# A change to a kernel

A Trainium2 kernel in Tile. Each change is traced through the code before it is run; then its result is given, and at the end why.

## The inputs

From the reference program:

~~~python
D_MODEL = 1024
BATCH = 1
SEQ = 256
DEPTH = 1
N_HEADS = 16
HEAD_DIM = 64
ATTN_WIDTH = N_HEADS * HEAD_DIM
MOBA_BLOCK = 256
MOBA_TOPK = 3
MOBA_QBLOCK = 32
SSD_EXPAND = 2
SSD_INNER = SSD_EXPAND * D_MODEL
SSD_HEAD_DIM = 64
SSD_HEADS = SSD_INNER // SSD_HEAD_DIM
SSD_GROUPS = 8
SSD_STATE = 128
SSD_CONV = 4
SSD_CHUNK = 256
SSD_GN = SSD_GROUPS * SSD_STATE
SSD_CONV_CH = SSD_INNER + 2 * SSD_GN
PEER_HEADS = 8
PEER_NKEYS = 128
PEER_EXPERTS = PEER_NKEYS * PEER_NKEYS
PEER_QDIM = 256
PEER_TOPK = 16
PEER_TBLOCK = 128
N_BRANCH = 2
EPS = 1e-6
IN_COLS = 3 * ATTN_WIDTH + SSD_INNER + SSD_CONV_CH + SSD_HEADS + N_BRANCH * D_MODEL
DEPTH_2 = 2
GRID_W = 64
CTX_LEN = 256
NA_HEADS = 8
NA_HEAD_DIM = 64
NA_WIDTH = NA_HEADS * NA_HEAD_DIM
NA_KH = 8
NA_KW = 16
HG_HEADS = 4
HG_KEY_DIM = 128
HG_VAL_DIM = 128
HG_KEY = HG_HEADS * HG_KEY_DIM
HG_VAL = HG_HEADS * HG_VAL_DIM
HG_CHUNK = 32
D_FF = 2816
CONV_W = 3
N_EVEN = (DEPTH_2 + 1) // 2
N_ODD = DEPTH_2 // 2
def setup_inputs(seed=0):
    out = dict(first_inputs(seed))
    for name, value in second_inputs(seed + 1).items():
        if name != "x":
            out[name + "_2"] = value
    return out
def setup_inputs(seed=0):
    import zlib
    import numpy as np
    out = dict(_drawn_inputs(seed))
    spreads = {}
    factors = {'norm1_g': 2.905,
     'q_norm_g': 8.0,
     'k_norm_g': 8.0,
     'conv_b': 3.471,
     'ssd_norm_g': 4.97,
     'norm2_g': 8.0,
     'ctx_2': 2.689,
     'norm_mix_w_2': 5.177,
     'norm_ffn_w_2': 6.795,
     'na_rpb_2': 8.0,
     'hg_lb_logits_2': 8.0,
     'hg_norm_w_2': 8.0,
     'od_conv_b_2': 64.0,
     'ffn_conv_b_2': 8.0,
     'final_norm_w_2': 8.149,
     'd_skip': 3.729}
    for name, (base, spread) in spreads.items():
        noise = np.random.default_rng([zlib.crc32(name.encode()), seed]).standard_normal(out[name].shape)
        drawn = base * np.exp(spread * noise) if base else spread * noise
        out[name] = __import__('jax').numpy.asarray(drawn.astype(out[name].dtype))
    for name, factor in factors.items():
        out[name] = (out[name] * factor).astype(out[name].dtype)
    return out
~~~

## The kernel

This version passes the check below. Parts that the changes do not touch are left out, as marked.

~~~python
import itertools
from contextlib import ExitStack
import numpy as np
import concourse.bass as bass
from concourse import mybir
F32 = mybir.dt.float32
F32R = mybir.dt.float32r
BF = mybir.dt.bfloat16
I32 = mybir.dt.int32
U32 = mybir.dt.uint32
AF = mybir.ActivationFunctionType
OP = mybir.AluOpType
AX = mybir.AxisListType
D = 1024
T = 256
EPS = 1e-6
NEG = -1e30
FF = 2816
def constants():
# ... lines 20 to 24 left out
    same = (i[:, None] // 32) == (i[None, :] // 32)
# ... lines 26 to 38 left out
    c = dict(
        ident=np.eye(128, dtype=np.float32), alibi=alibi, causal=causal,
# ... lines 41 to 46 left out
def program(tc, I, out, C, taps=None, upto=99):
    nc = tc.nc
    taps = taps or {}
    V, S, G, P, Q = nc.vector, nc.scalar, nc.gpsimd, nc.tensor, nc.sync
# ... lines 51 to 54 left out
    cst = top.enter_context(tc.tile_pool(name="cst", bufs=1, reuse_waits="tile"))
    psp = top.enter_context(tc.tile_pool(name="psp", bufs=2, space=bass.MemoryType.PSUM))
    stream = top.enter_context(tc.tile_pool(name="stream", bufs=3, reuse_waits="tile"))
# ... lines 58 to 60 left out
        def tile(self, *a, **k):
            return self.pool.tile(*a, **k)
    wrk = _W()
    mm_tags = [("mm",), 0]
    def ps_mm(shape=(128, 256)):
        mm_tags[1] += 1
        tag = mm_tags[0][mm_tags[1] % len(mm_tags[0])]
        return psp.tile(list(shape), F32, name=tag, bufs=4 if tag == "acc" else 2)
    def ps_tr(shape):
        return psp.tile(list(shape), F32, name="tr", bufs=2)
    def ps_acc(shape=(128, 512)):
        return psp.tile(list(shape), F32, name="acc", bufs=4)
    x0 = I["x"].rearrange("b (n p) d -> p (b n) d", p=128)
    ident = cst.tile([128, 128], F32, name="ident")
# ... lines 75 to 94 left out
    def load_stage(i, eng):
        st = wrk.tile([128, 128], F32, name="t256", bufs=3)
# ... lines 97 to 105 left out
    def put_stage(i, st, n):
        pt = ps_tr((128, 128))
        P.transpose(pt[:, :n], st[:n, :], ident[:n, :n])
        V.tensor_copy(cols[:, starts[i]:starts[i] + n], pt[:, :n])
    def col(name, i=0, n=1):
        key, idx = name.rstrip("0123456789"), name[len(name.rstrip("0123456789")):]
        stride = {"cw": (32,), "ab": (48, 8), "nm": (8,), "nf": (8,), "fw": (66, 22), "fb": (22,), "ow": (8,),
                  "lb": (8,)}.get(key, ())
        if name in colpos:
            key, idx = name, ""
        p = colpos[key] + sum(int(d) * w for d, w in zip(idx, stride)) + i
        return cols[:, p:p + n]
# ... lines 118 to 120 left out
    def prepare_cols():
        for w, nm_ in enumerate(("c", "cc")):
            S.activation(csil[:, w], col(nm_, 0, 8), AF.Tanh, scale=0.5)
            V.scalar_tensor_tensor(csil[:, w], csil[:, w], 1.0, col(nm_, 0, 8), op0=OP.add, op1=OP.mult)
            V.tensor_scalar(csil[:, w], csil[:, w], 0.5, None, op0=OP.mult)
        V.tensor_scalar(col("cw", 0, 128), col("cw", 0, 128), 0.5, None, op0=OP.mult)
        V.tensor_scalar(col("cb", 0, 32), col("cb", 0, 32), 0.5, None, op0=OP.mult)
    rowed = {slot: nc.dram_tensor(f"row_{slot}", (8, 128), F32, kind="Internal").ap()
             for slot in (0, 2, 3, 5, 6, 8, 9, 11, 12, "s0", "s1", "s2", "s3", "s4")}
    msc = cst.tile([128, 5, 8], F32, name="msc")
    mods = cst.tile([128, 14, 8], F32, name="mods")
    def ada(l, chunks, width, raws, accs, prods):
        rawc, prodc, accc = itertools.cycle(raws), itertools.cycle(prods), itertools.cycle(accs)
        for j, dests in chunks:
            acc_ = [next(accc) for _ in dests]
            for k in range(8):
                for o in range(0, D, width):
                    raw = next(rawc)
                    Q.dma_start(raw, I["ada_w_2"][l, k * 128:(k + 1) * 128, j * D + o:j * D + o + width])
                    for (slot, w), a in zip(dests, acc_):
                        a = a[:, o:o + width]
                        if k == 0:
                            S.activation(a, raw, AF.Copy, scale=csil[:, w, k:k + 1])
                        else:
                            t = next(prodc)
# ... lines 146 to 151 stand in the diff
                    for c in range(4):
# ... lines 153 to 158 stand in the diff
            pt = ps_tr((8, 128))
            P.transpose(pt, src, ident)
            row8 = cst.tile([8, 128], F32, name="row8", bufs=2)
            V.tensor_copy(row8, pt)
            Q.dma_start(rowed[slot], row8)
    def row(dst, slot):
        Q.dma_start(dst, bass.AP(tensor=rowed[slot].tensor, offset=0, ap=[[0, 128], [1, D]]))
# ... lines 166 to 168 left out
    after = []
    def held():
        st = ExitStack()
        for ins in after:
            st.enter_context(tc.issue_after(ins.ins))
        return st
    def split(raw, hi, lo, weights=False):
        S.activation(hi, raw, AF.Copy)
        eng = V
        if weights and pool_every[0]:
            pool_every[1] += 1
            eng = V if pool_every[1] % pool_every[0] else G
        eng.tensor_tensor(lo, raw, hi.bitcast(F32), op=OP.subtract)
    def mm3(ps, a, b, start, stop):
        ah, al = a
        bh, bl = b
        P.matmul(ps, ah, bh, start=start, stop=False)
        P.matmul(ps, ah, bl, start=False, stop=False)
        P.matmul(ps, al, bh, start=False, stop=stop)
# ... lines 188 to 194 stand in the diff
        return pool.tile([128, 1024], F32 if kind == "wraw" else F32R, name=name, bufs=n)
    def unit(dram):
        raw = buf("wraw")
        if len(dram.shape) == 3:
            raw = raw[:, :dram.shape[1] * dram.shape[2]].rearrange("p (k c) -> p k c", k=dram.shape[1])
        Q.dma_start(raw, dram)
        return raw
    def hilo():
        return buf("whi"), buf("wlo")
    def load_up(W, c0, n=256):
        units = []
        for u in range(2):
            raw = unit(W[u * 512:u * 512 + 512, c0:c0 + n].rearrange("(k p) c -> p k c", p=128))
            hi, lo = (t[:, :4 * n].rearrange("p (k c) -> p k c", k=4) for t in hilo())
            with held():
                split(raw, hi, lo, True)
            units.append((hi, lo))
        return units
    def load_dn(W, k0, gate=None, n=2, bufs=()):
        units = []
        for u in range(n):
            raw = unit(W[(k0 + u) * 128:(k0 + u + 1) * 128])
            hi, lo = bufs[u] if u < len(bufs) else hilo()
            with held():
                if gate is not None:
                    G.tensor_tensor(raw, raw, gate, op=OP.mult)
                split(raw, hi, lo, gate is None)
            units.append((hi, lo))
        return units
    def up_T(units, cg, h, ps, k0=0, nk=8, start=True, stop=True):
        for k in range(nk):
            hi, lo = units[k // 4]
            cs = slice(cg * 128, cg * 128 + 128)
            mm3(ps, (hi[:, k % 4, cs], lo[:, k % 4, cs]), (h[0][:, k0 + k], h[1][:, k0 + k]),
                start and k == 0, stop and k == nk - 1)
    def up_N(units, tt, h, ps):
        for k in range(8):
            hi, lo = units[k // 4]
            ts = slice(tt * 128, tt * 128 + 128)
            mm3(ps, (h[0][:, k, ts], h[1][:, k, ts]), (hi[:, k % 4], lo[:, k % 4]), k == 0, k == 7)
    def down(units, hk, acc, start, stop, free=False, tts=(0, 1)):
        n = len(units)
        steps = [(tt, u, (0, 1)) for u in range(n) for tt in tts]
        if stop:
            steps = [(0, u, (0, 1)) for u in range(n)] + [(1, u, (hf,)) for hf in range(2) for u in range(n)]
        def emit():
            for tt, u, halves in steps:
                hi, lo = units[u]
                ts = slice(tt * 128, tt * 128 + 128)
                ah, al = hk[u][0][:, ts], hk[u][1][:, ts]
                st_, sp_ = start and u == 0, stop and u == n - 1
                for hf in halves:
                    fs = slice(hf * 512, hf * 512 + 512)
                    P.matmul(acc[tt][hf], ah, hi[:, fs], start=st_, stop=False, skip_group_check=free)
                    P.matmul(acc[tt][hf], ah, lo[:, fs], start=False, stop=False, skip_group_check=free)
                for hf in halves:
                    fs = slice(hf * 512, hf * 512 + 512)
                    P.matmul(acc[tt][hf], al, hi[:, fs], start=False, stop=sp_ and not free, skip_group_check=free)
        if stop:
            with tc.manual_schedule(engines={mybir.EngineType.PE}):
                emit()
        else:
            emit()
    def start_acc(acc, x, stop=False):
        for tt in range(2):
            for hf in range(2):
                P.matmul(acc[tt][hf], ident, x[:, tt, hf * 512:hf * 512 + 512], start=True, stop=stop)
    def new_acc():
        return [[ps_acc() for _ in range(2)] for _ in range(2)]
    def rsqrt(v, mul, add):
        n = v.shape[-1]
        V.tensor_scalar(v, v, mul, add, op0=OP.mult, op1=OP.add)
        t = wrk.tile([128, 2, n], F32, name=f"rq{n}")
        y = wrk.tile([128, n], F32, name=f"ry{n}")
        V.tensor_scalar(t[:, 0].bitcast(I32), v.bitcast(I32), 1, None, op0=OP.logical_shift_right)
        V.tensor_scalar(y.bitcast(I32), t[:, 0].bitcast(I32), -1.0, float(0x5F3759DF), op0=OP.mult, op1=OP.add)
        for it in range(3):
            V.scalar_tensor_tensor(t[:, 1], y, -0.5, y, op0=OP.mult, op1=OP.mult)
            V.tensor_tensor(t[:, 1], t[:, 1], v, op=OP.mult)
# ... lines 274 to 297 stand in the diff
                    P.transpose(pt[:, k], t[:, hf * 512 + k * 128:hf * 512 + k * 128 + 128], ident)
                ks = slice(4 * hf, 4 * hf + 4)
                last = [S.activation(h[0][:, ks, ts], pt, AF.Copy),
                        V.tensor_tensor(h[1][:, ks, ts], pt, h[0][:, ks, ts].bitcast(F32), op=OP.subtract)]
        after[:] = last
    def halves(x):
        return lambda tt, hf: x[:, tt, hf * 512:hf * 512 + 512]
    def nat_T(src, h, nchunk, scale=None):
        for c in range(nchunk):
            pt = ps_tr((128, 256))
            for tt in range(2):
                P.transpose(pt[:, tt * 128:tt * 128 + 128], src(tt, c), ident)
            if scale is None:
                S.activation(h[0][:, c], pt, AF.Copy)
                V.tensor_sub(h[1][:, c], pt, h[0][:, c].bitcast(F32))
            else:
                raw = wrk.tile([128, 256], F32, name="t256", bufs=3)
                S.activation(raw, pt, AF.Copy, scale=scale(c))
                V.tensor_copy(h[0][:, c], raw)
                V.tensor_sub(h[1][:, c], raw, h[0][:, c].bitcast(F32))
# ... lines 318 to 324 left out
    late = b1.enter_context(tc.tile_pool(name="late1", bufs=1, reuse_waits="tile"))
    mem = b1.enter_context(tc.tile_pool(name="mem1", bufs=1, reuse_waits="tile"))
    wrk.pool = b1.enter_context(tc.tile_pool(name="wrk1", bufs=2, reuse_waits="tile"))
    widen(b1.enter_context(tc.tile_pool(name="str1", bufs=1, reuse_waits="tile")), 2, 1)
    Win = I["w_in"][0]
    x = mem.tile([128, 4, D], F32, name="xs")
    warm(ones[:, 0:1])
    Q.dma_start(x[:, 0], x0[:, 0])
    nrow = x[:, 2]
    S.dma_start(nrow, bcast_row(I["norm1_g"], D))
    Q.dma_start(x[:, 1], x0[:, 1])
    st1, st2 = load_stage(0, S), load_stage(1, G)
    pool_every[0] = 3
    h1 = (mem.tile([128, 8, T], F32R, name="h1h"), mem.tile([128, 8, T], F32R, name="h1l"))
    norm_T(halves(x), h1, nrow)
    after.clear()
    tap("h1", h1[0].bitcast(F32))
    alibi = mem.tile([128, 384], F32, name="alibi")
    G.dma_start(alibi, C["alibi"])
    causf = wrk.tile([128, 128], F32, name="t256", bufs=3)
    G.dma_start(causf, C["causal"])
    caus = mem.tile([128, 128], BF, name="caus")
    V.tensor_copy(caus, causf)
    dtw = late.tile([128, 4 * D], F32, name="xdt")
    tri = dtw[:, 0:128]
    V.tensor_scalar(tri, causf, 1.0, 0.0, op0=OP.add, op1=OP.max)
    identb = mem.tile([128, 128], BF, name="identb")
    V.tensor_copy(identb, ident)
    self_ = wrk.tile([96, 32], F32, name="t256", bufs=3)
# ... lines 354 to 363 left out
    qkT = late.tile([128, 2, 8, T], F32, name="A16")
    vN = late.tile([128, 2, D], F32, name="B8")
    for which in range(2):
        qn = keep.tile([128, 2, D], F32, name="C8")
        r16 = wrk.tile([128, 2, 16], F32, name="r16")
        for pc in range(4):
            un = load_up(Win, which * D + pc * 256)
# ... lines 371 to 374 left out
                sq = wrk.tile([128, 256], F32, name="t256", bufs=3)
# ... lines 376 to 382 left out
        for tt in range(2):
# ... lines 384 to 393 left out
    for pc in range(4):
        un = load_up(Win, 2 * D + pc * 256)
        for tt in range(2):
# ... lines 397 to 402 left out
    def attention():
# ... lines 404 to 434 left out
        last = None
        for h in range(16):
            new = weights(h)
            if last:
                values(h - 1, *last)
            last = new
# ... lines 441 to 446 left out
    def dt_path():
        un = load_up(Win, 9 * D, 128)
        ps = ps_mm()
# ... lines 450 to 453 left out
        for tt in range(2):
# ... lines 455 to 459 left out
        S.activation(e, e, AF.Exp, scale=-1.0)
        V.tensor_scalar(z, z, 0.0, None, op0=OP.max)
        V.tensor_scalar(w2, e, 2.0, None, op0=OP.add)
        V.reciprocal(w2, w2)
        V.tensor_tensor(e, e, w2, op=OP.mult)
        V.tensor_tensor(w2, e, e, op=OP.mult)
# ... lines 466 to 469 left out
        V.tensor_tensor(p, p, e, op=OP.mult)
        V.scalar_tensor_tensor(flat(0), p, 2.0, z, op0=OP.mult, op1=OP.add)
# ... lines 472 to 475 left out
        pc = ps_tr((128, 64))
# ... lines 477 to 479 left out
        S.activation(flat(1), pc, AF.Copy, scale=-1.0)
        pt = ps_tr((32, T))
        for tt in range(2):
# ... lines 483 to 493 left out
    def conv_chunk(ps, ch):
        acc = wrk.tile([128, T], F32, name="cacc", bufs=3)
        S.activation(acc, ps, AF.Identity, scale=col("cw3", ch), bias=col("cb", ch))
# ... lines 497 to 504 left out
        for tt in range(2):
            P.transpose(pt[:, tt], acc[:, tt * 128:tt * 128 + 128], ident)
        th = wrk.tile([128, T], F32, name="t256", bufs=3).rearrange("p (t c) -> p t c", t=2)
# ... lines 508 to 510 left out
        for tt in range(2):
# ... lines 512 to 518 left out
    def conv_piece(pc):
        un = load_up(Win, 5 * D + pc * 256)
        for cg in range(2):
            ch = pc * 2 + cg
            ps = ps_mm()
            up_T(un, cg, h1, ps)
            acc = conv_chunk(ps, ch)
            if ch >= 16:
                th = wrk.tile([128, T], F32, name="t256", bufs=3)
# ... lines 528 to 532 left out
    def gate_piece(g, pc):
        un = load_up(Win, 9 * D + 32 + g * D + pc * 256)
        for cg in range(2):
# ... lines 536 to 538 left out
    def z_piece(pc):
        un = load_up(Win, 3 * D + pc * 256)
        for tt in range(2):
# ... lines 542 to 547 left out
    xdt = late.tile([128, 2, 2 * D], F32, name="xdt")
# ... lines 549 to 561 left out
    zN = late.tile([128, 2, 2 * D], F32, name="A16")
# ... lines 563 to 574 left out
        V.tensor_tensor(m, m, cbs, op=OP.mult)
# ... lines 576 to 582 left out
    def ssd_scan():
        yo = None
        for g in range(8):
# ... lines 586 to 596 left out
            for r in range(4):
                h = g * 4 + r
                new = decays(h, cbs)
# ... lines 600 to 605 left out
            if g % 2 == 1:
                fs = slice((g - 1) * 256, (g + 1) * 256)
                for tt in range(2):
                    V.tensor_tensor(xs[:, tt, fs], yo[tt], xs[:, tt, fs], op=OP.add)
                    V.tensor_tensor(xs[:, tt, fs], xs[:, tt, fs], zN[:, tt, fs], op=OP.mult)
                    ss = wrk.tile([128, 2], F32, name="ss2", bufs=4)
                    scr = wrk.tile([128, 256], F32, name="t256", bufs=3)
# ... lines 613 to 616 left out
                    for j in range(2):
                        js = slice((g - 1 + j) * 256, (g + j) * 256)
                        V.tensor_scalar(xs[:, tt, js], xs[:, tt, js], ss[:, j:j + 1], None, op0=OP.mult)
    Wao, Wso = I["w_attn_o"][0], I["w_ssd_o"][0]
    def branch_a(pc):
        un = load_up(Wao, pc * 256)
        for cg in range(2):
            c = pc * 2 + cg
            ps = ps_mm()
            up_T(un, cg, aT, ps)
            V.scalar_tensor_tensor(gT[:, 0, c], gT[:, 0, c], 1.0, ps, op0=OP.add, op1=OP.mult)
# ... lines 628 to 638 left out
    for pc in range(4):
# ... lines 640 to 645 left out
    tap("xdt", xdt)
# ... lines 647 to 649 left out
    yT = (late.tile([128, 16, T], F32R, name="xdt"), late.tile([128, 16, T], F32R, name="A16"))
    nat_T(lambda tt, c: xs[:, tt, c * 128:(c + 1) * 128], yT, 16, scale=lambda c: col("sg", c))
    mT = (late.tile([128, 8, T], F32R, name="aTh"), late.tile([128, 8, T], F32R, name="B8"))
    for pc in range(4):
        pss = [ps_mm(), ps_mm()]
        for kh in range(2):
            un = load_up(Wso[kh * D:(kh + 1) * D], pc * 256)
            for cg in range(2):
                up_T(un, cg, yT, pss[cg], k0=8 * kh, start=kh == 0, stop=kh == 1)
        for cg in range(2):
            c = pc * 2 + cg
            V.scalar_tensor_tensor(gT[:, 1, c], gT[:, 1, c], 1.0, pss[cg], op0=OP.add, op1=OP.mult)
            V.tensor_tensor(gT[:, 1, c], gT[:, 1, c], gT[:, 0, c], op=OP.add)
            V.tensor_copy(mT[0][:, c], gT[:, 1, c])
            V.tensor_sub(mT[1][:, c], gT[:, 1, c], mT[0][:, c].bitcast(F32))
    tap("mT", gT[:, 1])
    x1d = nc.dram_tensor("x1_scratch", (2, 128, D), F32, kind="Internal").ap()
    x = keep.tile([128, 2, D], F32, name="C8")
    Q.dma_start(x, x0)
# ... lines 669 to 679 stand in the diff
    half0 = ExitStack()
    A = [half0.enter_context(tc.tile_pool(name="half0", bufs=1, side="right", reuse_waits="tile")), big]
    A = [A[i].tile([128, 64, T], F32, name=f"A{i}") for i in range(2)]
    xh = (big.tile([128, 8, T], F32R, name="xnh"), big.tile([128, 8, T], F32R, name="xnl"))
    blk = lambda b: A[b // 64][:, b % 64]
# ... lines 685 to 689 left out
    for s_, nm in enumerate(("peer_keys1", "peer_keys2")):
        S.dma_start(kraw[:, s_], I[nm][0].rearrange("h k d -> k h d"))
    sl8 = flat(80, 12)
    nrow = sl8[:, 2 * D:3 * D]
    Q.dma_start(nrow, bcast_row(I["norm2_g"], D))
    norm_T(lambda tt, hf: acc[tt][hf], xh, nrow, scr=(sl8[:, 0:D], sl8[:, D:2 * D]), eps=4 * EPS)
    for tt in range(2):
        for hf in range(2):
            V.tensor_scalar(x[:, tt, hf * 512:hf * 512 + 512], acc[tt][hf], 0.5, None, op0=OP.mult)
        Q.dma_start(x1d[tt], x[:, tt])
    tap("x1", x)
    for h in range(8):
        pt = ps_tr((128, 256))
# ... lines 703 to 714 stand in the diff
            mm3(ps, (hi[:, ks], lo[:, ks]), (xh[0][:, k], xh[1][:, k]), k == 0, k == 7)
        qc = blk(62 + c % 2)
        S.activation(qc, ps, AF.Copy)
        pt = ps_tr((128, 256))
        for tt in range(2):
# ... lines 720 to 722 left out
    wk = keep.tile([128, 4 * D], BF, name="C8")
# ... lines 724 to 726 left out
    oas = itertools.cycle([wk[:, 2816:3840].rearrange("p (i t) -> p i t", t=8),
                           wrk.tile([128, 128, 8], BF, name="oa", bufs=1)])
# ... lines 729 to 731 left out
    def topk():
        for tt in range(2):
# ... lines 734 to 740 left out
            for h in range(8):
# ... lines 742 to 749 left out
                yield
                V.tensor_tensor(cand.rearrange("p (a b) -> p a b", a=16),
                                v[:, 2 * h].unsqueeze(2).to_broadcast([128, 16, 16]),
                                v[:, 2 * h + 1].unsqueeze(1).to_broadcast([128, 16, 16]), op=OP.add)
# ... lines 754 to 758 left out
                yield
# ... lines 760 to 794 left out
            yield
    def gates(half):
        hs = slice(half * 64, half * 64 + 64)
        for t0 in range(0, T, 8):
            ts = slice(t0, t0 + 8)
# ... lines 800 to 802 left out
            ob = wrk.tile([128, 3, 64, 8], BF, name="ob")
# ... lines 804 to 809 left out
            dst = A[half][:, :, ts]
            V.tensor_tensor(dst, dst, pg.rearrange("p t b -> p b t"), op=OP.mult)
            yield
    Ut, Vt = I["peer_u"][0], I["peer_v"][0]
    POOL_U = set(range(77, 128, 2))
    POOL_V = set(range(1, 64, 2))
    def u_trans(b):
        raw = unit(Ut[b * 128:(b + 1) * 128])
        hi, lo = hilo()
        pts = []
        for q in range(2):
            pt = ps_acc((128, 512))
            for k in range(4):
                P.transpose(pt[:, k * 128:k * 128 + 128], raw[:, (4 * q + k) * 128:(4 * q + k) * 128 + 128], ident)
            pts.append(pt)
        for q in range(2):
            qs = slice(q * 512, q * 512 + 512)
            S.activation(hi[:, qs], pts[q], AF.Copy)
            if b in POOL_U:
                S.activation(raw[:, qs], pts[q], AF.Copy)
                G.tensor_tensor(lo[:, qs], raw[:, qs], hi[:, qs].bitcast(F32), op=OP.subtract)
            else:
                V.tensor_sub(lo[:, qs], pts[q], hi[:, qs].bitcast(F32))
        return hi, lo
    def u_blocks(b0, b1_):
        for b in range(b0, b1_):
            hi, lo = ut.pop(b)
            if b < 127:
                ut[b + 1] = u_trans(b + 1)
            ps = ps_mm()
            for k in range(8):
                ks = slice(k * 128, k * 128 + 128)
# ... lines 842 to 851 stand in the diff
        for b in range(b0, b1_):
            vs = vt.pop(b)
            if b < 127:
                vt[b + 1] = v_split(b + 1)
            wh = wrk.tile([128, T], F32R, name="wwh", bufs=2)
            wl = wrk.tile([128, T], F32R, name="wwl", bufs=2)
            split(blk(b), wh, wl)
            down([vs], [(wh, wl)], acc, False, b == 127)
            yield
    def both(*gens):
        live = [iter(g) for g, _ in gens]
        cnt = [0.0] * len(gens)
        while live:
# ... lines 865 to 869 left out
            yield
    ut, vt = {0: u_trans(0)}, {}
# ... lines 872 to 884 left out
    tap("iT", iT)
    g0 = gates(0)
    for i, _ in enumerate(u_blocks(76, 128)):
        if i * 32 // 50 > (i - 1) * 32 // 50:
# ... lines 889 to 899 stand in the diff
    for i, _ in enumerate(v_blocks(0, 64)):
        if i % 2:
            next(g1, None)
        if i % 5 in (1, 3):
            next(ada1, None)
    half0.close()
    def scales(i, slot, w):
        V.scalar_tensor_tensor(msc[:, i], mods[:, slot], 1.0, col(w, 0, 8), op0=OP.add, op1=OP.mult)
        to_row(f"s{i}", msc[:, i])
    st = ExitStack()
# ... lines 910 to 933 stand in the diff
    scales(3, 10, "nf1")
    b2.close()
    b3 = ExitStack()
    class Pools:
        def __init__(self, st, first=None, theirs="", **names):
            self.pools = {k: st.enter_context(tc.tile_pool(name=k, bufs=1, reuse_waits="tile")) for k in names}
            self.names = {n: k for k, ns in names.items() for n in ns.split()}
            self.pools[""] = first
            self.names.update((n, "") for n in theirs.split())
# ... lines 943 to 951 stand in the diff
        def __init__(self, *loads):
            self.loads, self.got = loads, {}
        def __getitem__(self, i):
            if i not in self.got:
                self.got[i] = self.loads[i]()
            return self.got[i]
    class Stage:
        def __init__(self, n, ups, down_, slots):
            self.n, self.ups, self.down_, self.slots = n, ups, down_, slots
            self.units = self.load(0)
        def load(self, g):
            W, cs = self.ups
            return Units(*[lambda c=c: load_up(W, c + g * 256) for c in cs],
                         lambda: load_dn(self.down_, 2 * g, self.grow))
# ... lines 966 to 972 left out
        def run(self, after_=None):
            h = (mem.tile([128, 8, T], F32R, name="hh"), mem.tile([128, 8, T], F32R, name="hl"))
            norm_T(lambda tt, hf: acc[tt][hf], h, self.r[:, 0], self.r[:, 1])
            last = None
            for g in range(self.n):
                hids = []
# ... lines 979 to 997 stand in the diff
            self.l = l
            super().__init__(FF // 256, (I["ffn_w_up_2"][l], (0, FF)), I["ffn_w_down_2"][l], slots)
        def make(self, un, h, cg, ch):
# ... lines 1001 to 1007 stand in the diff
            V.tensor_tensor(a, ps, a, op=OP.mult)
            return a
    class Mixer(Stage):
        def __init__(self, slots):
            super().__init__(4, (I["od_w_in_2"][0], (D, 2 * D, 0)), I["od_w_out_2"][0], slots)
        def make(self, un, h, cg, ch):
# ... lines 1014 to 1020 stand in the diff
            a = wrk.tile([128, T], F32, name="ca", bufs=3)
            conv3(a, c, "ow", "ob", ch)
            ps = ps_mm()
            up_T(un[2], cg, h, ps)
            V.tensor_tensor(a, ps, a, op=OP.mult)
            return a
    ffn0, mix1, ffn1 = Ffn(0, ("s1", 3, 5)), Mixer(("s2", 6, 8)), Ffn(1, ("s3", 9, 11))
    mem = Pools(st, early, "cnak cnav civ n8 hch hcl grow", mem="", last="hh hl")
# ... lines 1029 to 1041 stand in the diff
    V.tensor_tensor(lbc[:, 1], col("lb1", 0, 8), lbc[:, 2], op=OP.subtract)
    S.activation(lbc[:, 0:2], lbc[:, 0:2], AF.Exp)
    V.tensor_tensor(lbc[:, 1], lbc[:, 1], lbc[:, 0], op=OP.add)
    V.reciprocal(lbc[:, 1], lbc[:, 1])
    V.tensor_tensor(lbc[:, 0], lbc[:, 0], lbc[:, 1], op=OP.mult)
    V.tensor_scalar(lbc[:, 1], lbc[:, 0], -0.5, 0.5, op0=OP.mult, op1=OP.add)
    V.tensor_scalar(lbc[:, 2], lbc[:, 0], 0.5, -0.5, op0=OP.mult, op1=OP.add)
# ... lines 1049 to 1051 left out
    G.dma_start(rmask, C["rowmask"])
    win = mt([128, 64], "win")
    G.dma_start(win, C["win"])
    resets = mt([128, 1536], "resets", BF)
    rf = Ff[:, 0:2].rearrange("p a b -> p (a b)")[:, 0:1536]
    G.dma_start(rf, C["resets"])
    V.tensor_copy(resets, rf)
    mdir = [mt([128, 128], "mfwd", I32), mt([128, 128], "mbwd", I32)]
    G.dma_start(mdir[0], C["mfwd"])
    G.dma_start(mdir[1], C["mbwd"])
    nw = mt([128, 512], "nw")
    G.dma_start(nw, bcast_row(I["hg_norm_w_2"], 512))
    V.tensor_scalar(nw, nw, 0.5, None, op0=OP.mult)
# ... lines 1065 to 1068 left out
    for d in range(2):
        for i in range(2):
            G.memset(atb[d][i], 0.0)
            G.memset(tots[d][i], NEG)
    naq, nak, cnak = mt([128, 4, T], "naq"), mt([128, 4, T], "nak"), mt([128, 4, T], "cnak")
# ... lines 1074 to 1077 left out
    mixn = mem.tile([128, 2, D], F32, name="n8")
    def copy_T(dst, scale=1.0):
        def put(ps, i):
            S.activation(dst[:, i], ps, AF.Copy, scale=scale)
        return put
    def gate_T(d, which):
        def put(ps, i):
            o = F[:, d, i // 2, which, i % 2]
            S.activation(o, ps, AF.Tanh, scale=0.5)
            j = d * 4 + i
            V.tensor_scalar(o, o, lbc[:, 2, j:j + 1], lbc[:, 1, j:j + 1], op0=OP.mult, op1=OP.add)
        return put
    def silu(o, ps):
        S.activation(o, ps, AF.Tanh, scale=0.5)
        V.scalar_tensor_tensor(o, o, 1.0, ps, op0=OP.add, op1=OP.mult)
    def ev_in(c0, puts, natural=False):
        for pc in range(2):
            un = load_up(Wev, c0 + pc * 256)
            for hsrc, put in puts:
                for u in range(2):
                    ps = ps_mm()
                    if natural:
                        up_N(un, u, hsrc, ps)
                        put(ps, u, slice(pc * 256, pc * 256 + 256))
                    else:
                        up_T(un, u, hsrc, ps)
                        put(ps, pc * 2 + u)
                yield
# ... lines 1106 to 1110 left out
    def nattn():
        base = I["na_rpb_2"]
        def load_bias(hd):
            raw = wrk.tile([128, 2, 256], F32, name="braw", bufs=1)
            for tt in range(2):
                for rr in range(2):
                    r = 2 * tt + rr
                    src = bass.AP(tensor=base.tensor, offset=base.offset + hd * 465 + (7 - r) * 31 - 48,
                                  ap=[[1, 64], [31, 4], [1, 64]])
                    G.dma_start(raw[rr * 64:rr * 64 + 64, tt].rearrange("p (r c) -> p r c", r=4), src)
            bias = wrk.tile([128, 2, 256], F32, name="bias")
# ... lines 1122 to 1152 left out
        last, bias = None, load_bias(0)
        for hd in range(8):
            nb = load_bias(hd + 1) if hd < 7 else None
            for tt in range(2):
                new = weights(hd, tt, bias)
                if last:
                    values(*last)
                last = new
                yield
            bias = nb
        values(*last)
    LF, KD = {}, {}
    def logs(d):
        LF[d] = mem.tile([128, 2, 2, 2, T], F32, name=("lf", "hch")[d])
        S.activation(LF[d].rearrange("p a b c t -> p (a b c t)"), F[:, d].rearrange("p a b c t -> p (a b c t)"), AF.Ln,
                     scale=-1.0, bias=1.0)
# ... lines 1169 to 1185 left out
        V.tensor_tensor(flat3(e), flat3(e), flat3(kk), op=OP.mult)
# ... lines 1187 to 1193 left out
        for which, dst in enumerate((kdl, kdc)):
# ... lines 1195 to 1214 left out
    def hgrn(mixH):
        def states(hd, d):
# ... lines 1217 to 1220 left out
            for tt in range(2):
                ts = slice(tt * 128, tt * 128 + 128)
# ... lines 1223 to 1229 left out
            for vh in range(2):
                vs = slice(hd * 128 + vh * 64, hd * 128 + vh * 64 + 64)
# ... lines 1232 to 1241 left out
                V.tensor_tensor_scan(sv, et, pm, 0.0, op0=OP.mult, op1=OP.add)
                st_.append(sv.rearrange("p (v n) -> p n v", n=8))
            return hd, d, at_, st_, qe
        oN, ivm = {}, {}
        def by_chunk(hd):
            ivm[hd] = []
            for tt, name in enumerate(("s", "pT")):
                t = wrk.tile([128, 512], F32, name=name).rearrange("p (v n) -> p v n", n=4)
                G.tensor_tensor(t, iv[:, tt, hd * 128:hd * 128 + 128].unsqueeze(2).to_broadcast([128, 128, 4]),
                                rmask.unsqueeze(1).to_broadcast([128, 128, 4]), op=OP.mult)
                ivm[hd].append(t)
        def outputs(hd, d, at_, st_, qe):
            if d == 0:
                oN[hd] = ps_mm((128, 2, 128))
# ... lines 1256 to 1260 left out
                for n in range(8):
                    tt, i = n // 4, n % 4
                    P.matmul(o[32 * i:32 * i + 32, tt, vh * 64:vh * 64 + 64], qe[:, n * 32:n * 32 + 32],
                             st_[vh][:, 7 - n if d else n], start=False, stop=d == 1 and vh == 1 and n == 7,
                             skip_group_check=True, tile_position=(0, 32 * i))
# ... lines 1266 to 1272 stand in the diff
            cs = slice(hd * 128, hd * 128 + 128)
            ms = slice(512 + hd * 128, 640 + hd * 128)
            for tt in range(2):
                V.scalar_tensor_tensor(mixn[:, tt, ms], o[:, tt], ss[:, tt:tt + 1], gN[:, tt, cs], op0=OP.mult, op1=OP.mult)
        last = None
        by_chunk(0)
        for hd in range(4):
            if hd < 3:
                by_chunk(hd + 1)
            for d in range(2):
                if hd % 2 == 0:
                    queries(d, hd // 2)
                new = states(hd, d)
                if last:
                    outputs(*last)
                    if d == 0:
                        nat_T(lambda tt, c: mixn[:, tt, (4 + hd - 1) * 128:(4 + hd) * 128],
                              [t[:, hd - 1:hd] for t in mixH], 1)
                last = new
                yield
# ... lines 1293 to 1299 stand in the diff
    na, pr = nattn(), prep()
    units = itertools.chain(
        ev_in(2048, [(hc, gate_T(0, 1)), (h, gate_T(0, 0))]),
        ev_in(3072, [(hc, copy_N(civ)), (h, copy_N(iv))], True),
        ev_in(2560, [(hc, gate_T(1, 1)), (h, gate_T(1, 0))]),
        ev_in(1536, [(h, lambda ps, i: silu(hq[:, i], ps))]),
        ev_in(3584, [(h, gate_N)], True))
    hg = mixA = None
    for i, _ in enumerate(units):
# ... lines 1309 to 1312 left out
        if i == 11:
            for _ in na:
                pass
            mixA = (mt([128, 4, T], "naq", F32R), mt([128, 4, T], "nak", F32R))
            mixH = (mt([128, 4, T], "cnak", F32R), mt([128, 4, T], "cnav", F32R))
            hg = hgrn(mixH)
        if i == 14:
            nat_T(lambda tt, c: mixn[:, tt, c * 128:(c + 1) * 128], mixA, 4)
        if i >= 14:
            next(hg)
    Weo = I["ev_w_out_2"][0]
    ua = load_dn(Weo, 0, grow, 4)
    acc = [None, None]
    def out_att(tt):
        acc[tt] = [ps_acc(), ps_acc()]
        for hf in range(2):
            P.matmul(acc[tt][hf], ident, x[:, tt, hf * 512:hf * 512 + 512], start=True, stop=True)
        for u in range(4):
            down(ua[u:u + 1], [(mixA[0][:, u], mixA[1][:, u])], acc, False, False, True, (tt,))
            yield
    o0 = out_att(0)
    for i, _ in enumerate(hg):
        if i < 6:
            next(o0, None)
        if i == 2:
            hh2, hl2 = mt([128, 2, D], "hh", F32R), mt([128, 2, D], "hl", F32R)
            ub = load_dn(Weo, 4, grow, 4, [(hh2[:, 0], hl2[:, 0]), (hh2[:, 1], hl2[:, 1])])
# ... lines 1340 to 1347 stand in the diff
    mem = Pools(st, mem="")
    wrk.pool = st.enter_context(tc.tile_pool(name="wrk5", bufs=2, reuse_waits="tile"))
    widen(st.enter_context(tc.tile_pool(name="str5", bufs=1, reuse_waits="tile")), 3, 7)
    fw = mem.tile([128, D], F32, name="fw")
    S.dma_start(fw, bcast_row(I["final_norm_w_2"], D))
    ffn0.rows()
    ffn0.run(mix1)
    mix1.run(ffn1)
# ... lines 1356 to 1362 stand in the diff
            (Q, S)[hf].dma_start(out.rearrange("b (n p) d -> n p (b d)", p=128)[tt][:, fs], scr[:, fs])
    st.close()
    b3.close()
    top.close()
def kernel(**inputs):
# ... lines 1368 to 1371 left out
    arrays, I, C = {}, {}, {}
    for group, prefix, aps in ((inputs, "in_", I), (constants(), "const_", C)):
        for name, a in group.items():
            a = lay_out(name, a)
            arrays[prefix + name] = a
            aps[name] = nc.dram_tensor(prefix + name, a.shape, mybir.dt.from_np(a.dtype), kind="ExternalInput").ap()
    out = nc.dram_tensor("out_0", (1, T, D), F32, kind="ExternalOutput").ap()
    with tile.TileContext(nc, schedule_with_timeline_sim=True) as tc:
        program(tc, I, out, C)
    r = run_bass_kernel_spmd(nc, [arrays], core_ids=[0])
    return r.results[0]["out_0"]
~~~

## The check

Each version is built for the chip and then run in the instruction-level simulator with its race detector on. The run must end, and the outputs must be finite and agree with the reference within bounds. A version can fail by a data race, a semaphore race, a deadlock, NaN or inf, wrong values, a read of memory that it has not written, or a refusal by the build. The simulator fills memory that was never written with NaN and refuses most reads of bytes that still belong to an earlier tile. Tile gives a tile its slot at its first write; tiles of one tag take their slots in the order in which the code first writes them, while other ready work may be reordered; a deadlock over slots is found when the kernel is built.

## Change 1, to the kernel above

~~~diff
--- before.py
+++ after.py
@@ -146,6 +146,7 @@
                             S.activation(t, raw, AF.Copy, scale=csil[:, w, k:k + 1])
                             G.tensor_tensor(a, a, t, op=OP.add)
                     yield
+            yield
             for (slot, w), a in zip(dests, acc_):
                 for q in range(2):
                     pt = ps_tr((128, 4, 128))
@@ -153,6 +154,8 @@
                         P.transpose(pt[:, c], a[:, (4 * q + c) * 128:(4 * q + c) * 128 + 128], ident)
                     V.tensor_reduce(mods[:, slot, 4 * q:4 * q + 4], pt, axis=AX.X, op=OP.add)
                 V.tensor_tensor(mods[:, slot], mods[:, slot], col(f"ab{l}{j}", 0, 8), op=OP.add)
+            yield
+            for slot, w in dests:
                 to_row(slot, mods[:, slot])
     def to_row(slot, src):
         if slot in rowed:
@@ -188,7 +191,7 @@
     turns = {}
     def widen(pool=None, raw=0, parts=0):
         for kind, n in (("wraw", raw), ("whi", parts), ("wlo", parts)):
-            turns[kind] = itertools.cycle([(stream, kind, 3)] * 3 + [(pool, kind + "x", n)] * n)
+            turns[kind] = itertools.cycle([(pool, kind + "x", n)] * n + [(stream, kind, 3)] * 3)
     widen()
     def buf(kind):
         pool, name, n = next(turns[kind])
@@ -274,24 +277,28 @@
             V.scalar_tensor_tensor(v if it == 2 else y, t[:, 1], 1.5, y, op0=OP.add, op1=OP.mult)
     def warm(src):
         S.activation(wrk.tile([128, 1], F32, name="warm"), src, AF.Sqrt, scale=0.0, bias=ones[:, 0:1])
-    def rms_rstd(src, scr, eps=EPS):
+    def rms_rstd(src, eps=EPS):
         ss = wrk.tile([128, 2], F32, name="ss", bufs=4)
         for hf in range(2):
-            S.activation(scr[:, hf * 512:hf * 512 + 512], src(hf), AF.Square, accum_out=ss[:, hf:hf + 1])
+            S.activation(wrk.tile([128, 512], BF, name="junk"), src(hf), AF.Square, accum_out=ss[:, hf:hf + 1])
         V.tensor_scalar(ss[:, 0:1], ss[:, 0:1], 1.0 / D, eps, op0=OP.mult, op1=OP.add)
         S.activation(ss[:, 1:2], ss[:, 1:2], AF.Sqrt, scale=1.0 / D, bias=ss[:, 0:1])
         V.reciprocal(ss[:, 1:2], ss[:, 1:2])
         return ss[:, 1:2]
     def norm_T(src, h, scale, shift=None, scr=None, eps=EPS):
+        fs = [slice(0, 512), slice(512, 1024)]
         for tt in range(2):
             ts = slice(tt * 128, tt * 128 + 128)
             t = scr[tt] if scr else wrk.tile([128, D], F32, name="scr")
-            rs = rms_rstd(lambda hf: src(tt, hf), t, eps)
+            if shift is not None:
+                for hf in range(2):
+                    V.tensor_tensor(t[:, fs[hf]], src(tt, hf), scale[:, fs[hf]], op=OP.mult)
+            rs = rms_rstd(lambda hf: src(tt, hf), eps)
             for hf in range(2):
-                fs = slice(hf * 512, hf * 512 + 512)
-                last = V.scalar_tensor_tensor(t[:, fs], src(tt, hf), rs, scale[:, fs], op0=OP.mult, op1=OP.mult)
-                if shift is not None:
-                    (G, V)[hf].tensor_tensor(t[:, fs], t[:, fs], shift[:, fs], op=OP.add)
+                if shift is None:
+                    V.scalar_tensor_tensor(t[:, fs[hf]], src(tt, hf), rs, scale[:, fs[hf]], op0=OP.mult, op1=OP.mult)
+                else:
+                    V.scalar_tensor_tensor(t[:, fs[hf]], t[:, fs[hf]], rs, shift[:, fs[hf]], op0=OP.mult, op1=OP.add)
             for hf in range(2):
                 pt = ps_tr((128, 4, 128))
                 for k in range(4):
@@ -669,11 +676,23 @@
     acc = new_acc()
     V.tensor_scalar(x, x, 2.0, None, op0=OP.mult)
     start_acc(acc, x)
-    for k0 in range(0, 8, 2):
+    extra = [late.tile([128, 4, D], F32R, name=n) for n in ("xdt", "A16")]
+    tail = load_dn(I["w_out"][0], 4, None, 4, [(extra[0][:, u], extra[1][:, u]) for u in range(4)])
+    for k0 in (0, 2):
         un = load_dn(I["w_out"][0], k0)
-        down(un, [(mT[0][:, k0 + u], mT[1][:, k0 + u]) for u in range(2)], acc, False, k0 == 6)
+        down(un, [(mT[0][:, k0 + u], mT[1][:, k0 + u]) for u in range(2)], acc, False, False)
+    widen()
+    Wq = I["w_peer_q"][0]
+    def q_unit(c):
+        raw = unit(Wq[:, c * 128:(c + 1) * 128].rearrange("(k p) c -> p k c", p=128)).rearrange("p k c -> p (k c)")
+        hi, lo = hilo()
+        with held():
+            split(raw, hi, lo)
+        return hi, lo
+    qu = [q_unit(0), q_unit(1)]
+    warm(mT[0][:, 7, T - 1:].bitcast(F32))
+    down(tail, [(mT[0][:, 4 + u], mT[1][:, 4 + u]) for u in range(4)], acc, False, True)
     b1.close()
-    widen()
     b2 = ExitStack()
     big = b2.enter_context(tc.tile_pool(name="big", bufs=1, reuse_waits="tile"))
     wrk.pool = b2.enter_context(tc.tile_pool(name="wrk2", bufs=2, reuse_waits="tile"))
@@ -703,12 +722,8 @@
         for s_ in range(2):
             P.transpose(pt[:, s_ * 128:s_ * 128 + 128], kraw[:, s_, h], ident)
         S.activation(kT[:, 2 * h:2 * h + 2].rearrange("p c k -> p (c k)"), pt, AF.Copy)
-    Wq = I["w_peer_q"][0]
     for c in range(16):
-        raw = unit(Wq[:, c * 128:(c + 1) * 128].rearrange("(k p) c -> p k c", p=128)).rearrange("p k c -> p (k c)")
-        hi, lo = hilo()
-        with held():
-            split(raw, hi, lo)
+        hi, lo = qu.pop(0) if qu else q_unit(c)
         ps = ps_mm()
         for k in range(8):
             ks = slice(k * 128, k * 128 + 128)
@@ -842,10 +857,11 @@
                 mm3(ps, (hi[:, ks], lo[:, ks]), (xh[0][:, k], xh[1][:, k]), k == 0, k == 7)
             S.activation(blk(b), ps, AF.Gelu)
             yield
+    last_hi = [None]
     def v_split(b):
         raw = unit(Vt[b * 128:(b + 1) * 128])
         hi, lo = hilo()
-        S.activation(hi, raw, AF.Copy)
+        last_hi[0] = S.activation(hi, raw, AF.Copy)
         (G if b in POOL_V else V).tensor_tensor(lo, raw, hi.bitcast(F32), op=OP.subtract)
         return hi, lo
     def v_blocks(b0, b1_):
@@ -889,11 +905,12 @@
             next(g0, None)
     for _ in g0:
         pass
-    xx = big.tile([128, 2, D], F32, name="xnh")
-    Q.dma_start(xx, x1d.rearrange("n p d -> p n d"))
+    xx = [unit(x1d[tt]) for tt in range(2)]
+    vt[0] = v_split(0)
     acc = new_acc()
-    start_acc(acc, xx)
-    vt[0] = v_split(0)
+    for tt in range(2):
+        for hf in range(2):
+            P.matmul(acc[tt][hf], ident, xx[tt][:, hf * 512:hf * 512 + 512], start=True, stop=False)
     at, pt_ = big.tile([128, 2, D], F32, name="xnh"), big.tile([128, 2, D], F32, name="xnl")
     ada1 = ada(1, [(j, [(6 + j, 0)]) for j in range(6)], D, [pt_[:, 0], pt_[:, 1]], [at[:, 0]], [at[:, 1]])
     g1 = gates(1)
@@ -910,24 +927,26 @@
     early = st.enter_context(tc.tile_pool(name="early", bufs=1, side="right", reuse_waits="tile"))
     F = early.tile([128, 2, 2, 2, 2, T], F32, name="F")
     Ff = F.rearrange("p a b c d t -> p (a b c d t)").rearrange("p (n d) -> p n d", d=D)
-    scales(0, 1, "nm0")
-    scales(1, 4, "nf0")
-    scales(4, 13, "nm0")
     cx = early.tile([128, 2, D], F32, name="n8")
     Q.dma_start(cx, I["ctx_2"].rearrange("b (n p) d -> p (b n) d", p=128))
     hc = (early.tile([128, 8, T], F32R, name="hch"), early.tile([128, 8, T], F32R, name="hcl"))
     def context():
         row(Ff[:, 2], "s4")
         row(Ff[:, 3], 12)
-        norm_T(halves(cx), hc, Ff[:, 2], Ff[:, 3], scr=(Ff[:, 0], Ff[:, 1]))
+        with tc.issue_after(last_hi[0].ins):
+            norm_T(halves(cx), hc, Ff[:, 2], Ff[:, 3], scr=(Ff[:, 0], Ff[:, 1]))
         after.clear()
         row(Ff[:, 2], "s0")
         row(Ff[:, 3], 0)
     for i, _ in enumerate(v_blocks(64, 128)):
         if i % 5 in (1, 3):
             next(ada1, None)
+        if i in (4, 6, 8):
+            scales(*((0, 1, "nm0"), (1, 4, "nf0"), (4, 13, "nm0"))[i // 2 - 2])
         if i == 20:
             context()
+    Wev = I["ev_w_in_2"][0]
+    first = [load_up(Wev, 512)]
     for _ in ada1:
         pass
     scales(2, 7, "nm1")
@@ -943,9 +962,10 @@
         def tile(self, shape, dt, name):
             return self.pools[self.names.get(name, "mem")].tile(shape, dt, name=name)
     def conv3(dst, src, wn, bn, ch):
-        S.activation(dst, src, AF.Identity, scale=col(wn + "1", ch), bias=col(bn, ch))
+        first = S.activation(dst, src, AF.Identity, scale=col(wn + "1", ch), bias=col(bn, ch))
         V.scalar_tensor_tensor(dst[:, 1:], src[:, :T - 1], col(wn + "0", ch), dst[:, 1:], op0=OP.mult, op1=OP.add)
         V.scalar_tensor_tensor(dst[:, :T - 1], src[:, 1:], col(wn + "2", ch), dst[:, :T - 1], op0=OP.mult, op1=OP.add)
+        return first
     def hid_tiles():
         return (wrk.tile([128, T], F32R, name="hdh", bufs=6), wrk.tile([128, T], F32R, name="hdl", bufs=6))
     class Units:
@@ -979,19 +999,21 @@
                 for cg in range(2):
                     hd = hid_tiles()
                     a = self.make(self.units, h, cg, 2 * g + cg)
+                    if g == 0 and cg == 0:
+                        after[:] = [self.mark]
                     split(a, hd[0], hd[1])
                     hids.append(hd)
                 new = self.units[len(self.ups[1])], hids
-                if g:
+                if 0 < g < self.n - 1:
                     down(*last, acc, False, False, True)
-                elif after_:
+                elif after_ and g == 0:
                     after_.rows()
-                last = new
+                last = new if g < self.n - 1 else (last[0] + new[0], last[1] + new[1])
                 self.units = self.load(g + 1)
             if after_:
                 after_.units[0]
                 after_.units[1]
-            warm(last[1][1][0][:, 0:1].bitcast(F32))
+            warm(last[1][3][0][:, 0:1].bitcast(F32))
             down(*last, acc, False, True, True)
     class Ffn(Stage):
         def __init__(self, l, slots):
@@ -1001,7 +1023,7 @@
             ps = ps_mm()
             up_T(un[0], cg, h, ps)
             a = wrk.tile([128, T], F32, name="ca", bufs=3)
-            conv3(a, ps, f"fw{self.l}", f"fb{self.l}", ch)
+            self.mark = conv3(a, ps, f"fw{self.l}", f"fb{self.l}", ch)
             S.activation(a, a, AF.Gelu)
             ps = ps_mm()
             up_T(un[1], cg, h, ps)
@@ -1014,7 +1036,7 @@
             ps = ps_mm()
             up_T(un[0], cg, h, ps)
             c = wrk.tile([128, T], F32, name="cc", bufs=3)
-            S.activation(c, ps, AF.Copy)
+            self.mark = S.activation(c, ps, AF.Copy)
             ps = ps_mm()
             up_T(un[1], cg, h, ps)
             V.tensor_tensor(c, ps, c, op=OP.mult)
@@ -1029,13 +1051,13 @@
     wrk.pool = st.enter_context(tc.tile_pool(name="wrk4", bufs=2, reuse_waits="tile"))
     widen(st.enter_context(tc.tile_pool(name="str4", bufs=1, reuse_waits="tile")), 1, 1)
     h = (mem.tile([128, 8, T], F32R, name="hh"), mem.tile([128, 8, T], F32R, name="hl"))
+    first.append(load_up(Wev, 768))
     norm_T(lambda tt, hf: acc[tt][hf], h, Ff[:, 2], Ff[:, 3], scr=(Ff[:, 0], Ff[:, 1]))
     x = keep.tile([128, 2, D], F32, name="C8")
     for tt in range(2):
         for hf in range(2):
             V.tensor_copy(x[:, tt, hf * 512:hf * 512 + 512], acc[tt][hf])
     tap("x2", x)
-    Wev = I["ev_w_in_2"][0]
     lbc = wrk.tile([128, 3, 8], F32, name="lbc", bufs=1)
     V.tensor_tensor(lbc[:, 2], col("lb0", 0, 8), col("lb1", 0, 8), op=OP.max)
     V.tensor_tensor(lbc[:, 0], col("lb0", 0, 8), lbc[:, 2], op=OP.subtract)
@@ -1266,7 +1288,7 @@
             if d == 0:
                 return
             ss = wrk.tile([128, 2], F32, name="ss4")
-            scr = wrk.tile([128, 256], F32, name="t256", bufs=3)
+            scr = wrk.tile([128, 512], BF, name="junk")
             for tt in range(2):
                 S.activation(scr[:, 0:128], o[:, tt], AF.Square, accum_out=ss[:, tt:tt + 1])
             rsqrt(ss, 1.0 / 128, 4 * EPS)
@@ -1293,7 +1315,13 @@
         outputs(*last)
         yield
         nat_T(lambda tt, c: mixn[:, tt, 896:1024], [t[:, 3:4] for t in mixH], 1)
-    for g in (ev_in(512, [(hc, copy_T(cnak)), (h, copy_T(nak))]), ev_in(0, [(h, copy_T(naq, 0.125))]),
+    for hsrc, put in ((hc, copy_T(cnak)), (h, copy_T(nak))):
+        for pc in range(2):
+            for u in range(2):
+                ps = ps_mm()
+                up_T(first[pc], u, hsrc, ps)
+                put(ps, pc * 2 + u)
+    for g in (ev_in(0, [(h, copy_T(naq, 0.125))]),
               ev_in(1024, [(hc, copy_N(cnav)), (h, copy_N(nav))], True)):
         for _ in g:
             pass
@@ -1340,8 +1368,11 @@
         if i == 6:
             for _ in itertools.chain(o0, out_att(1)):
                 pass
-    for u in range(4):
-        down(ub[u:u + 1], [(mixH[0][:, u], mixH[1][:, u])], acc, False, u == 3, True)
+    widen()
+    ffn0.units[0]
+    warm(mixn[:, 1, D - 1:])
+    for u in (0, 2):
+        down(ub[u:u + 2], [(mixH[0][:, u + v], mixH[1][:, u + v]) for v in range(2)], acc, False, u == 2, True)
     tap("mixn", mixn)
     st.close()
     st = ExitStack()
@@ -1356,7 +1387,7 @@
     ffn1.run()
     for tt in range(2):
         scr = wrk.tile([128, D], F32, name="scr")
-        rs = rms_rstd(lambda hf: acc[tt][hf], scr)
+        rs = rms_rstd(lambda hf: acc[tt][hf])
         for hf in range(2):
             fs = slice(hf * 512, hf * 512 + 512)
             V.scalar_tensor_tensor(scr[:, fs], acc[tt][hf], rs, fw[:, fs], op0=OP.mult, op1=OP.mult)
~~~

### Trace

1. The diff in order.
 - `ada`: two more yields per chunk, with `to_row` after the second.
 - `widen`: pool buffers now come before the stream ones.
 - `rms_rstd`: squares go to a new `wrk` tag `junk`, [128,512] BF. `norm_T`: with a shift, the scale multiply comes first.
 - w_out: units 4..7 are preloaded into `late` tags `xdt` and `A16`; `widen()`, `q_unit`, `qu` and `warm` move ahead of the final `down`.
 - `last_hi` records a `v_split` activation; `xx` moves from tag `xnh` to two `unit` raws.
 - `scales` moves into the v loop; `context` gains `issue_after`; `first` preloads Wev 512 and 768.
 - `conv3` returns its activation, `mark` feeds `after`, and the last two `down` groups merge.
 - hgrn scratch becomes `junk`. `ffn0.units[0]` is loaded early, and the `ub` downs are paired.

2. `ada`: are rows or scales used before they exist? For ada1 each chunk has 8 + 2 = 10 yields, 60 over six chunks. Each 64-trip loop with `i % 5 in (1, 3)` gives 26 calls, so 52 in all. The remainder is drained by `for _ in ada1: pass`, which precedes `scales(2, 7, ...)` and `scales(3, 10, ...)`. Slots 1, 4 and 13 belong to the earlier ada pass, whose driving lines are left out. `at[:, 0]` is read by the transposes before the next chunk writes it in code order. Closed on printed lines.

3. `scales` at i = 4, 6, 8: `i // 2 - 2` is 0, 1, 2, so `s0`, `s1`, `s4` are written. `context()` at i = 20 reads `s4`, slot 12, `s0` and slot 0, all after those trips.

4. `norm_T`: is the value unchanged? With a shift, t = src·scale, then t·rs + shift, the same formula as before. Without a shift the old instruction stays. `rms_rstd` forms ss0/D + eps, then sqrt(ss1/D + ss0), as before. `t` no longer carries squares, so the early multiply is not overwritten. `src` may be PSUM, but only one PSUM tensor enters each Vector instruction, which the Trainium skill's PSUM page permits. `last` is still bound inside the loop before `after[:] = last`.

5. `junk`: does a bf16 output spoil the sum? The Trainium skill's activation-table page says that the accumulator output adds the fp32 results, and `ss` is F32. Nothing reads `junk`. Its use in hgrn writes `scr[:, 0:128]` against a 128-wide `o[:, tt]`. It costs 1024 bytes × 2 bufs = 2 KiB in each `wrk` pool that uses it; the total cannot be formed because tile lines are left out.

6. w_out: `extra` is [128,4,1024] F32R, 16384 bytes, the size of `xdt` (4·1024·4) and of `A16` (2·8·256·4). Its previous owner, `yT`, is last read in the pc loop above, so first writes wait on matmuls already issued in code. Units: k0 = 0 gives 0,1; k0 = 2 gives 2,3; `tail` gives 4..7 against `mT[..][:, 4 + u]`. Each is used once. With stop, steps are tt 0 for u 0..3, then tt 1 by half; the stop flag falls at u = 3 on every bank. `warm` reads `mT[0][:, 7, 255:]`, [128,1], written by `tensor_copy` for c = 7.

7. `qu` after `widen()`: two of three stream `whi` slots are taken, from `top`, so they survive `b1.close()`. Loop c = 0,1 pops, c = 2 takes the third, and c = 3 waits for the matmuls of c = 0, already issued. No cycle.

8. `xx`: two stream raws plus the raw of `v_split(0)` make three, the tag's `bufs`. `v_split(1)` needs one of these slots, such as that of `xx[0]`, whose readers are the four start matmuls placed before. `x1d` is written much earlier by `Q.dma_start(x1d[tt], x[:, tt])`. Tag `xnh` passes from `xh` straight to `at`; `xh`'s last matmuls are in `u_blocks`. Closed.

9. `first`: four units must be live at once. `load_up(Wev, 512)` takes two stream slots. After `widen(..., 1, 1)` the ring starts with the pool, so `load_up(Wev, 768)` takes `whix` and then stream: 3 + 1 = 4, exactly the capacity. The next `hilo` is in `ev_in(0, ...)`, after the new loop has issued every reader. The loop runs (hc, h) × pc × u with `put(ps, pc * 2 + u)`, filling indices 0..3 for each destination. Could `first` land in a closed pool? Printed calls leave the stream-only ring active in b2, and a stream tile outlives `b2.close()`.

10. Merged downs, FFN n = 11: g = 0 runs `rows`; g = 1..9 issues down for groups 0..8; g = 10 joins 9 and 10, and the final down covers both. Mixer n = 4: groups 0,1 go inside and 2,3 join. No group is skipped or doubled. `hids` has four entries, so `last[1][3]` exists; four hid tiles fit in 6 buffers.

11. Do the ring slots suffice there? `widen(..., 3, 7)` gives 10. FFN: let group 9's down units be i, i+1. Group 10 ups are i+2..i+5, its downs i+6, i+7; `after_.units[0]` takes i+8, i+9 and `units[1]` takes i+10, i+11. So i+10 may wait for a slot of the tag of unit i, which the down emitted later still reads. Is this a deadlock? That down reads `last` units, hids and `acc`; none depends on i+10. `manual_schedule` names only PE, and the loads put nothing on PE. The blocked activation on ACT may be passed by `warm`, because other ready work may be reordered. Mixer: downs i, i+1, ups i+2..i+7, downs i+8, i+9, then i+10..i+13; i+10, i+11 and i+12 can wait on ups already consumed, and i+13 waits for the final down. The raws have 6 slots and are read only by their splits, so no loop passes through them. The final down never waits for a blocked load.

12. Held edges: `mark` is the activation of g = 0, cg = 0, earlier in code than any split held on it, and its inputs `un[0]` were loaded under the previous `after`. `last_hi[0]` at i = 20 is the last `v_split` already issued. Neither edge points forward.

13. `ffn0.units[0]` with stream only: at that point `ub` holds two `hilo` tiles, perhaps both in stream. The second new unit may wait for `down(ub...)`, emitted just after and independent of it. `mixn[:, 1, 1023]` is written by hd 3's `ms` slice 896..1023 for tt = 1. The pairs u = 0, 2 cover all four units, with `free` set.

14. Weighing: values are preserved, every moved read has an earlier writer, and each ring fits or waits on independent work. The riskiest access is `after_.units[1]` taking the slot of a down unit still to be read; it closes because `down(*last, acc, False, True, True)` uses nothing from that load. Residual risk lies in the 2 KiB of `junk` and in how the build orders the blocked load. The forecast is a pass.

Verdict before the run: it passes the check (chance of passing: 77 in 100).

### Result

The version passed the check.

## Why change 1 passed

A near version deadlocked:

~~~text
DeadlockException: Deadlock detected!
Tile whi_18070 (needed by I-18072, InstActivation from kernel.py::179) is waiting for a slot of tag 'whi' (without tag= or offset=, a tile's tag is its name) of pool 'stream' (bufs=3); all of that tag's slots are held by whi_17988, whi_17994, whi_18064.
Tile wraw_18461 (needed by I-18462, InstDMACopy from kernel.py::203) is waiting for a slot of tag 'wraw' (without tag= or offset=, a tile's tag is its name) of pool 'stream' (bufs=3); all of that tag's slots are held by wraw_18068, wraw_18391, wraw_18455.
[cut]
~~~

From that version to this one:

~~~diff
--- before.py
+++ after.py
@@ -192,5 +192,5 @@
     def widen(pool=None, raw=0, parts=0):
         for kind, n in (("wraw", raw), ("whi", parts), ("wlo", parts)):
-            turns[kind] = itertools.cycle([(stream, kind, 3)] * 3 + [(pool, kind + "x", n)] * n)
+            turns[kind] = itertools.cycle([(pool, kind + "x", n)] * n + [(stream, kind, 3)] * 3)
     widen()
     def buf(kind):
~~~

The tightest place is `first`, which keeps four units live. `first = [load_up(Wev, 512)]` fills two of the three `whi` slots of `stream`. Then `widen(..., 1, 1)` builds a new ring, and `first.append(load_up(Wev, 768))` needs two more.

The ring expression `[(pool, kind + "x", n)] * n + [(stream, kind, 3)] * 3` gives `whix` first and then the last `stream` slot: 1 + 3 = 4.

The near version's ring begins with three `stream` turns, so both new units ask for `whi`, a fourth tile for three slots, while `whix` stays unused. The message fits: `whi_18070` waits while `whi_17988`, `whi_17994` and `whi_18064` hold the slots. These are likely the two units of 512 and the first of 768; each pair lies 6 ids apart.

The first unit of 512 is read again for `h`, after the `hc` matmuls that need `first[1]`. `ps_mm` tiles of one tag are first written in code order, and both `bufs` of tag `mm` are held by the `hc` groups that need `first[1]`, so the `h` group cannot overtake. The slot therefore waits for the unit that waits for it. `wraw_18068`, likely the raw of the blocked split, stays held, and `wraw_18461` queues behind it.

The deciding rule is slot allocation per tag, three `bufs`, with first writes in code order; it comes from the code, the stated check and the message.

On a chip. No chip run of this version is shown, and a pass in the simulator leaves that open.

The trace in hindsight. The forecast was right. Step 9 decided it: it counted four live units, `whix` first and then `stream`, and found "exactly the capacity". The near version's deadlock confirms that count. Of its details, these two are false, and neither bears on the verdict. Step 8 gives `xx[0]` four readers: two of the four start matmuls read it, and the other two read `xx[1]`. Step 11 says that the raws are read only by their splits: in `load_dn` with a gate, `G.tensor_tensor(raw, raw, gate, op=OP.mult)` reads the raw as well, ahead of the split. Step 2 left the earlier ada pass to lines that are left out. Step 11 leaned on the guess that the blocked activation "may be passed by `warm`", and step 13 on "perhaps both in stream". The pass settles that neither place deadlocks in the build, and that the extra 2 KiB of `junk` in step 14 fits. It does not show in which order the blocked loads were scheduled.

To carry over. When tiles are prefetched across a reset of a rotating buffer ring, count the tiles still live in each pool and follow the new ring's first turns: enough slots in total does not help if the ring asks the full pool first.
